# A change to a kernel

A Trainium2 kernel in Tile for eight cores. Each change is traced through the code before it is run; then its result is given, and at the end why.

## The inputs

From the reference program:

~~~python
D_MODEL = 2048
BATCH = 1
SEQ = 256
DEPTH = 1
HEAD_DIM = 64
N_NSA_HEADS = D_MODEL // (2 * HEAD_DIM)
N_NSA_KV = N_NSA_HEADS // 4
NSA_HPG = N_NSA_HEADS // N_NSA_KV
N_SB_HEADS = D_MODEL // (4 * HEAD_DIM)
N_FOX_HEADS = D_MODEL // (4 * HEAD_DIM)
MIX_WIDTH = (N_NSA_HEADS + N_SB_HEADS + N_FOX_HEADS) * HEAD_DIM
CMP_LEN = 32
CMP_STRIDE = 16
SLC_LEN = 64
SLC_TOPK = 8
WINDOW = 512
Q_BLOCK = 128
N_GROUPS = 4
EXPERTS_PER_GROUP = 4
N_EXPERTS = N_GROUPS * EXPERTS_PER_GROUP
INNER_TOPK = 2
D_FF_EXPERT = D_MODEL // 8
ALPHA = (2 * DEPTH) ** 0.25
BETA_INIT = (8 * DEPTH) ** -0.25
EPS = 1e-5
NEG_BIG = -1e30
SEL_BONUS = 1e6
NSA_Q_W = N_NSA_HEADS * HEAD_DIM
NSA_KV_W = N_NSA_KV * HEAD_DIM
SB_W = N_SB_HEADS * HEAD_DIM
FOX_W = N_FOX_HEADS * HEAD_DIM
PROJ_SIZES = (NSA_Q_W, NSA_KV_W, NSA_KV_W, NSA_KV_W, NSA_KV_W, NSA_KV_W, NSA_KV_W, 3 * N_NSA_HEADS, SB_W, SB_W, SB_W, FOX_W, FOX_W, FOX_W, N_FOX_HEADS)
V_PARTS = (2, 4, 6, 10, 13)
F32 = jnp.float32
~~~

## The kernel

This version passes the check below.

~~~python
import contextlib
import numpy as np
import ml_dtypes
from concourse import mybir, bass
BF = mybir.dt.bfloat16
F32 = mybir.dt.float32
ACT = mybir.ActivationFunctionType
ALU = mybir.AluOpType
AX = mybir.AxisListType
GROUP = [list(range(8))]
ALPHA = 2.0 ** 0.25
EPS = 1e-5
NEG = -1e30
CORES = ("core_a", "core_b", "hbm")
C_NQ, C_CK, C_CV, C_SK, C_SV, C_WK, C_WV, C_NG = 0, 1024, 1280, 1536, 1792, 2048, 2304, 2560
C_SBQ, C_SBK, C_SBV, C_FQ, C_FK, C_FV, C_FF = 2608, 3120, 3632, 4144, 4656, 5168, 5680
def input_shard_spec():
    return {
        "w_out": (None, None, CORES),
        "fox_forget_bias": (None, CORES),
        "norm_sb": (None, CORES),
        "norm_fox": (None, CORES),
        "expert_w_gate": (None, CORES, None, None),
        "expert_w_up": (None, CORES, None, None),
        "expert_w_down": (None, None, None, CORES),
    }
def _consts():
    p = np.arange(128)
    ident = np.eye(128)
    causal = np.where(p[None, :] > p[:, None], NEG, 0.0)
    strict_t = np.where(p[:, None] >= p[None, :], NEG, 0.0)
    u = (p[:, None] <= p[None, :]).astype(np.float64)
    nl = -(p[:, None] >= p[None, :]).astype(np.float64)
    t = np.arange(256).reshape(2, 128).T
    n = np.arange(16)
    cmask = np.where(16 * n[None, None, :] + 31 > t[:, :, None], NEG, 0.0)
    valid = 0.5 * (t >= 31)
    ak = np.zeros((128, 256))
    ak[:3] = np.arange(256)[None, :]
    ae = np.zeros((128, 16))
    ae[:3] = (16 * n + 31)[None, :]
    ae[:3, 15] = 0
    iota1 = np.tile(np.arange(1, 129)[None, :], (128, 1))
    cb = np.concatenate([ident, causal, strict_t, u, nl, cmask.reshape(128, 32), iota1, valid], axis=1)
    aug = np.concatenate([ak[:3], ae[:3]], axis=1)
    sl = np.zeros((8, 3, 1024), dtype=np.float64)
    own = np.zeros((8, 34))
    for c in range(8):
        for h in range(4):
            s = float(np.float32(2.0 ** (-8.0 * (4 * (c // 2) + h + 1) / 16)))
            for i in range(3):
                hi = float(np.asarray(s).astype(ml_dtypes.bfloat16))
                sl[c, i, h * 256:(h + 1) * 256] = hi
                s -= hi
        for e in range(2):
            own[c, e * 16 + 2 * c + e] = 1.0
        own[c, 32] = 1 - c % 2
        own[c, 33] = c % 2
    e3 = np.eye(3)
    return cb.astype(ml_dtypes.bfloat16), aug.astype(ml_dtypes.bfloat16), e3.astype(np.float32), sl.astype(ml_dtypes.bfloat16), own.astype(np.float32)
def kernel(tc, ins, outs):
    nc = tc.nc
    cb_np, aug_np, e3_np, sl_np, own_np = _consts()
    aug_d = nc.inline_tensor(aug_np, name="aug")
    e3_d = nc.inline_tensor(e3_np, name="e3")
    cb_d = nc.inline_tensor(cb_np, name="cb")
    sl_d = nc.inline_tensor(sl_np, name="slopes")
    own_d = nc.inline_tensor(own_np, name="ownm")
    V, S, T, G = nc.vector, nc.scalar, nc.tensor, nc.gpsimd
    D = nc.sync
    w_in = ins["w_in"][0].rearrange("(k p) c -> p k c", p=128)
    x_d = ins["x"][0]
    S.preload_act_table_set("natural_log_exp_and_others")
    pid = nc.sync.partition_id()
    grp = pid // 2
    par = pid % 2
    with contextlib.ExitStack() as st:
        pool = st.enter_context(tc.sbuf_pool(name="sb", bufs=1))
        pp = st.enter_context(tc.psum_pool(name="ps", bufs=2))
        st.enter_context(tc.manual_schedule(engines={mybir.EngineType.PE, mybir.EngineType.DVE, mybir.EngineType.Activation, mybir.EngineType.Pool}))
        def sb(shape, dt, name, tag=None):
            return pool.tile(shape, dt, name=name, tag=tag or name)
        def ps(shape, dt, tag):
            return pp.tile(shape, dt, name=tag, tag=tag)
        xs = sb([128, 2, 2048], BF, "xs", "big0")
        cb = sb([128, cb_np.shape[1]], BF, "cb")
        x_v = x_d.rearrange("(t p) c -> p t c", p=128)
        D.dma_start(out=xs[:, :, 0:1024], in_=x_v[:, :, 0:1024])
        D.dma_start(out=cb[:], in_=cb_d[:, :])
        D.dma_start(out=xs[:, :, 1024:2048], in_=x_v[:, :, 1024:2048])
        ident = cb[:, 0:128]
        causal = cb[:, 128:256]
        strict_t = cb[:, 256:384]
        cmask = cb[:, 640:672]
        iota1 = cb[:, 672:800]
        ub = cb[:, 384:512]
        cf = sb([128, 384], F32, "cf")
        ones2 = sb([128, 256], F32, "ones2")
        onesb = sb([128, 128], BF, "onesb")
        zb = sb([128, 512], BF, "zb")
        V.memset(zb[:], 0.0)
        def warm(n, N=256):
            wt = ps([128, 512], F32, "pp")
            for _ in range(n):
                T.matmul(wt[:, 0:N], zb[:, 0:128], zb[:, 0:N], start=True, stop=True)
        warm(18)
        validf = sb([128, 2], F32, "validf")
        epst = sb([128, 1], F32, "epst")
        G.memset(ones2[:, 0:128], 1.0)
        G.memset(ones2[:, 128:256], -1.0)
        G.memset(onesb[:], 1.0)
        G.memset(epst[:], EPS)
        G.tensor_copy(cf[:, 0:128], ident)
        G.tensor_copy(cf[:, 128:384], cb[:, 384:640])
        G.tensor_copy(validf[:], cb[:, 800:802])
        identf, f_u, f_nl = cf[:, 0:128], cf[:, 128:256], cf[:, 256:384]
        f_one, f_none = ones2[:, 0:128], ones2[:, 128:256]
        def wdma(t_ap, cols, off):
            D.dma_start(out=t_ap, in_=w_in[:, :, bass.ds(off, cols)])
        w_q = sb([128, 16, 256], BF, "w_q", "wq")
        wdma(w_q[:], 256, C_NQ + grp * 256)
        w_k = sb([128, 16, 64], BF, "w_k")
        wdma(w_k[:], 64, C_SK + par * 512 + grp * 64)
        qT = sb([67, 4, 256], BF, "qT")
        kT = sb([67, 256], BF, "kT")
        kcT = sb([67, 16], BF, "kcT")
        qF = sb([67, 256], BF, "qF")
        kF = sb([67, 256], BF, "kF")
        e3 = sb([67, 3], F32, "e3")
        G.memset(qF[64:67, :], 1.0)
        D.dma_start(out=qT[64:67].rearrange("p h t -> p (h t)"), in_=sl_d[bass.ds(pid, 1), :, :].rearrange("a r c -> (a r) c"))
        D.dma_start(out=kT[64:67, :], in_=aug_d[:, 0:256])
        D.dma_start(out=kcT[64:67, :], in_=aug_d[:, 256:272])
        D.dma_start(out=e3[64:67, :], in_=e3_d[:, :])
        w_v1 = sb([128, 16, 80], BF, "w_v1")
        wdma(w_v1[:, :, 0:64], 64, C_SV + par * 512 + grp * 64)
        wdma(w_v1[:, :, 64:76], 12, C_NG + grp * 12)
        wdma(w_v1[:, :, 76:77], 1, C_FF + pid)
        fb = sb([128, 1], BF, "fb")
        D.dma_start(out=fb[:], in_=ins["fox_forget_bias"][0].partition_broadcast(128))
        own = sb([128, 34], F32, "own")
        D.dma_start(out=own[:], in_=own_d[bass.ds(pid, 1), :].rearrange("a c -> (a c)").partition_broadcast(128))
        def wload2(off0, off1, name, tag):
            t = sb([128, 16, 128], BF, name, tag)
            wdma(t[:, :, 0:64], 64, off0)
            wdma(t[:, :, 64:128], 64, off1)
            return t
        posr = sb([32, 2, 64], BF, "posr")
        for i, s in enumerate("kv"):
            D.dma_start(out=posr[:, i, :], in_=ins["cmp_pos_" + s][0])
        w_c = wload2(C_CK + grp * 64, C_CV + grp * 64, "w_c", "wt0")
        cw1 = sb([128, 2, 16, 64], BF, "cw1")
        cw2 = sb([64, 2, 64], BF, "cw2")
        for i, s in enumerate("kv"):
            for half in range(2):
                D.dma_start(out=cw1[half * 64:half * 64 + 64, i, :, :],
                            in_=ins["cmp_w1_" + s][0, half * 16:half * 16 + 16].rearrange("l d e -> d l e"))
            D.dma_start(out=cw2[:, i, :], in_=ins["cmp_w2_" + s][0])
        w_sb = wload2(C_SBQ + pid * 64, C_SBK + pid * 64, "w_sb", "wt1")
        w_f = wload2(C_FQ + pid * 64, C_FK + pid * 64, "w_f", "wt2")
        w_v2 = sb([128, 16, 128], BF, "w_v2", "wt3")
        wdma(w_v2[:, :, 0:64], 64, C_SBV + pid * 64)
        wdma(w_v2[:, :, 64:128], 64, C_FV + pid * 64)
        ngc = sb([128, 1], BF, "ngc")
        D.dma_start(out=ngc[0:64, :], in_=ins["norm_sb"][0].rearrange("(p o) -> p o", o=1))
        D.dma_start(out=ngc[64:128, :], in_=ins["norm_fox"][0].rearrange("(p o) -> p o", o=1))
        ngr = sb([8, 128], BF, "ngr")
        D.dma_start(out=ngr[:], in_=ins["norm_nsa"][0].rearrange("(k p) -> k p", p=128))
        w_o = sb([128, 2, 8, 256], BF, "w_o")
        wo_d = ins["w_out"][0]
        D.dma_start(out=w_o[:, 0], in_=wo_d[0:1024].rearrange("(r p) c -> p r c", p=128))
        D.dma_start(out=w_o[0:64, 1], in_=wo_d[1024:1536].rearrange("(r p) c -> p r c", p=64))
        xo = sb([128, 2, 256], BF, "xo")
        D.dma_start(out=xo[:], in_=x_v[:, :, bass.ds(pid * 256, 256)])
        D.dma_start(out=w_o[64:128, 1], in_=wo_d[1536:2048].rearrange("(r p) c -> p r c", p=64))
        def gate_dma(t_ap, src_ap):
            G.tensor_copy(t_ap, src_ap)
        xT = sb([128, 16, 256], BF, "xT", "big1")
        for kq in range(4):
            pt = ps([128, 4, 256], BF, "pt")
            for j in range(4):
                k = kq * 4 + j
                for tt in range(2):
                    T.transpose(pt[:, j, tt * 128:(tt + 1) * 128], xs[:, tt, k * 128:(k + 1) * 128], ident)
            if kq % 2 == 0:
                V.tensor_copy(xT[:, kq * 4:kq * 4 + 4, :], pt[:])
            else:
                S.copy(xT[:, kq * 4:kq * 4 + 4, :], pt[:])
        def projT(w, M=128, c0=0):
            acc = ps([128, 256], F32, "pp")
            for k in range(16):
                T.matmul(acc[0:M, :], w[:, k, c0:c0 + M], xT[:, k, :], start=(k == 0), stop=(k == 15))
            return acc
        def qk_pair(w, qd, kd):
            a = projT(w)
            V.tensor_scalar(qd, a[0:64, :], 0.125, None, op0=ALU.mult)
            S.copy(kd, a[64:128, :])
        def projN(w, c0, N):
            acc = ps([128, 2, 256], F32, "pp")
            for tt in range(2):
                for k in range(16):
                    T.matmul(acc[:, tt, 0:N], xT[:, k, tt * 128:(tt + 1) * 128], w[:, k, c0:c0 + N], start=(k == 0), stop=(k == 15))
            return acc
        for i in range(2):
            a = projT(w_q, 128, i * 128)
            V.tensor_scalar(qT[0:64, 2 * i], a[0:64], 0.125, None, op0=ALU.mult)
            S.mul(qT[0:64, 2 * i + 1], a[64:128], 0.125)
        a = projT(w_k, 64)
        S.copy(kT[0:64], a[0:64])
        nm = sb([128, 2, 4], F32, "nm")
        rs = sb([128, 2, 4], F32, "rs")
        PTs = []
        def scores(pr):
            sA = ps([128, 2, 256], F32, "sc")
            sB = ps([128, 2, 128], F32, "sc")
            for h in range(2):
                hh = 2 * pr + h
                T.matmul(sA[:, h, :], qT[:, hh, 128:256], kT[:, :], start=True, stop=False)
                T.matmul(sA[:, h, 128:256], ident, causal, start=False, stop=True)
            for h in range(2):
                hh = 2 * pr + h
                T.matmul(sB[:, h, :], qT[:, hh, 0:128], kT[:, 0:128], start=True, stop=False)
                T.matmul(sB[:, h, :], ident, causal, start=False, stop=True)
            P = sb([128, 6, 128], BF, f"P{pr}")
            V.reduce_max(nm[:, 1, 2 * pr:2 * pr + 2], sA[:], axis=AX.X, negate=True)
            V.reduce_max(nm[:, 0, 2 * pr:2 * pr + 2], sB[:], axis=AX.X, negate=True)
            for h in range(2):
                hh = 2 * pr + h
                S.activation(P[:, 2 + 2 * h:4 + 2 * h, :].rearrange("p a b -> p (a b)"), sA[:, h, :], ACT.Exp, bias=nm[:, 1, hh:hh + 1], accum_out=rs[:, 1, hh:hh + 1])
            for h in range(2):
                hh = 2 * pr + h
                S.activation(P[:, h, :], sB[:, h, :], ACT.Exp, bias=nm[:, 0, hh:hh + 1], accum_out=rs[:, 0, hh:hh + 1])
            return P
        def ptrans(pr, P):
            ptp = ps([128, 6, 128], BF, "pt")
            for i in range(6):
                T.transpose(ptp[:, i, :], P[:, i, :], ident)
            PT = sb([128, 6, 128], BF, f"PT{pr}")
            V.tensor_copy(PT[:, 0:3], ptp[:, 0:3])
            S.copy(PT[:, 3:6], ptp[:, 3:6])
            return PT
        def pv(PT):
            po = ps([128, 2, 2, 64], F32, "po")
            for h in range(2):
                T.matmul(po[:, 0, h, :], PT[:, h, :], v1[:, 0, :], start=True, stop=True)
            for h in range(2):
                T.matmul(po[:, 1, h, :], PT[:, 2 + 2 * h, :], v1[:, 0, :], start=True, stop=False)
                T.matmul(po[:, 1, h, :], PT[:, 3 + 2 * h, :], v1[:, 1, :], start=False, stop=True)
            return po
        a = projN(w_v1, 0, 77)
        P0 = scores(0)
        v1 = sb([128, 2, 64], BF, "v1")
        gt = sb([128, 2, 12], F32, "gt")
        fz = sb([128, 2], F32, "fz")
        fa = sb([128, 2], F32, "fa")
        nlf = sb([128, 2], F32, "nlf")
        V.tensor_copy(v1[:], a[:, :, 0:64])
        S.activation(gt[:], a[:, :, 64:76], ACT.Exp, scale=-1.0)
        V.tensor_tensor(fz[:], a[:, :, 76], fb[:].to_broadcast([128, 2]), op=ALU.add)
        S.activation(fa[:], fz[:], ACT.Abs)
        S.activation(fa[:], fa[:], ACT.Exp, scale=-1.0)
        S.activation(fa[:], fa[:], ACT.Ln, bias=1.0)
        V.tensor_scalar(gt[:], gt[:], 1.0, None, op0=ALU.add)
        V.reciprocal(gt[:], gt[:])
        V.tensor_scalar(fz[:], fz[:], -1.0, 0.0, op0=ALU.mult, op1=ALU.max)
        V.tensor_tensor(nlf[:], fz[:], fa[:], op=ALU.add)
        posT = sb([128, 32], F32, "posT")
        pst = ps([128, 32], BF, "pt")
        T.transpose(pst[:], posr[:].rearrange("l i d -> l (i d)"), ident[0:32, 0:32])
        V.tensor_copy(posT[:], pst[:])
        x2 = sb([128, 2, 16, 16], BF, "x2")
        a = projT(w_c)
        av = a[:].rearrange("p (n l) -> p n l", l=16)
        P1 = scores(1)
        for i in range(2):
            src = slice(64 * i, 64 * i + 64)
            for half in range(2):
                V.tensor_tensor(x2[64 * half:64 * half + 64, i, 0:15, :], av[src, half:half + 15, :],
                                posT[src, 16 * half:16 * half + 16].unsqueeze(1).to_broadcast([64, 15, 16]), op=ALU.add)
        cps = ps([67, 256], F32, "po")
        n3 = [nlf[:, t_:t_ + 1].to_broadcast([128, 3]) for t_ in range(2)]
        T.matmul(cps[64:67, 0:128], n3[0], f_u, start=True, stop=True)
        T.matmul(cps[64:67, 128:256], n3[0], f_one, start=True, stop=False)
        T.matmul(cps[64:67, 128:256], n3[1], f_u, start=False, stop=True)
        c1 = sb([128, 3, 256], F32, "c1")
        cbh = sb([67, 3, 256], BF, "cbh")
        r3 = slice(64, 67)
        S.copy(c1[r3, 0], cps[r3])
        for i_ in range(3):
            G.tensor_copy(cbh[r3, i_], c1[r3, i_])
            if i_ < 2:
                G.tensor_tensor(c1[r3, i_ + 1], c1[r3, i_], cbh[r3, i_], op=ALU.subtract)
        G.tensor_scalar(c1[r3, 0], cbh[r3, 0], e3[r3, 0:1], None, op0=ALU.mult)
        G.tensor_scalar(c1[r3, 1], cbh[r3, 1], e3[r3, 1:2], None, op0=ALU.mult)
        G.tensor_scalar(c1[r3, 2], cbh[r3, 2], e3[r3, 2:3], None, op0=ALU.mult)
        G.tensor_tensor(c1[r3, 0], c1[r3, 0], c1[r3, 1], op=ALU.add)
        G.tensor_tensor(kF[r3], c1[r3, 0], c1[r3, 2], op=ALU.add)
        PTs.append(ptrans(0, P0))
        hps = ps([64, 2, 16], F32, "po")
        for i in range(2):
            for l in range(16):
                T.matmul(hps[:, i, 0:15], cw1[:, i, l, :], x2[:, i, 0:15, l], start=(l == 0), stop=(l == 15))
        hx = sb([64, 2, 15], F32, "hx")
        hg = sb([64, 2, 15], F32, "hg")
        hT = sb([64, 15], BF, "hT")
        hTv = sb([64, 4, 32], BF, "hTv")
        G.memset(hTv[:], 0.0)
        V.tensor_copy(hx[:], hps[:, :, 0:15])
        V.tensor_tensor(hg[:], hx[:], hx[:], op=ALU.mult)
        V.tensor_scalar(hg[:], hg[:], 0.044715, 1.0, op0=ALU.mult, op1=ALU.add)
        V.tensor_tensor(hg[:], hg[:], hx[:], op=ALU.mult)
        S.activation(hg[:], hg[:], ACT.Exp, scale=-2.0 * 0.7978845608028654)
        gtv = gt[:].rearrange("p t (h j) -> p t h j", j=3)
        gsel = sb([128, 2, 4], F32, "gsel")
        gsl2 = sb([128, 2, 4], F32, "gsl2")
        V.tensor_scalar(gsel[:], gtv[:, :, :, 1], own[:, 32:33], None, op0=ALU.mult)
        V.tensor_scalar(gsl2[:], gtv[:, :, :, 2], own[:, 33:34], None, op0=ALU.mult)
        V.tensor_tensor(gsel[:], gsel[:], gsl2[:], op=ALU.add)
        V.tensor_scalar(hg[:], hg[:], 1.0, None, op0=ALU.add)
        V.reciprocal(hg[:], hg[:])
        V.tensor_tensor(hT[:], hg[:, 0], hx[:, 0], op=ALU.mult)
        V.tensor_tensor(hTv[:, :, 0:15], hg[:, 1].unsqueeze(1).to_broadcast([64, 4, 15]), hx[:, 1].unsqueeze(1).to_broadcast([64, 4, 15]), op=ALU.mult)
        vc = sb([128, 4, 64], BF, "vc")
        G.memset(vc[:], 0.0)
        PTs.append(ptrans(1, P1))
        V.reciprocal(rs[:], rs[:])
        V.tensor_tensor(rs[:], rs[:], gsel[:], op=ALU.mult)
        qS = sb([64, 256], BF, "qS")
        kS = sb([64, 256], BF, "kS")
        qk_pair(w_sb, qS[:], kS[:])
        kps = ps([64, 16], F32, "po")
        vps = ps([128, 64], F32, "po")
        T.matmul(kps[:, 0:15], cw2[:, 0, :], hT[:], start=True, stop=True)
        T.matmul(vps[:], hTv[:].rearrange("p h n -> p (h n)"), cw2[:, 1, :], start=True, stop=True)
        V.tensor_copy(kcT[0:64, 0:15], kps[:, 0:15])
        for h in range(4):
            hp = slice(32 * h, 32 * h + 32)
            (V.tensor_copy if h % 2 else S.copy)(vc[hp, h, :], vps[hp, :])
        def zmm(t, final):
            T.matmul(t[:, 0:256], kS[:, 0:128], qS[:, :], start=True, stop=False)
            T.matmul(t[:, 0:128], ident, strict_t, start=False, stop=final)
            T.matmul(t[:, 256:384], kS[:, 128:256], qS[:, 128:256], start=True, stop=False)
            T.matmul(t[:, 256:384], ident, strict_t, start=False, stop=final)
        zA = ps([128, 384], F32, "sc")
        zmm(zA, True)
        sp = sb([128, 384], F32, "sp")
        sa = sb([128, 384], F32, "sa")
        S.activation(sa[:], zA[:], ACT.Abs)
        S.activation(sa[:], sa[:], ACT.Exp, scale=-1.0)
        S.activation(sa[:], sa[:], ACT.Ln, bias=1.0)
        on = sb([128, 2, 4, 64], F32, "on")
        for pr in range(2):
            po = pv(PTs[pr])
            hs = slice(2 * pr, 2 * pr + 2)
            V.tensor_tensor(on[:, :, hs], po[:], rs[:, :, hs].unsqueeze(3).to_broadcast([128, 2, 2, 64]), op=ALU.mult)
        sC = ps([128, 2, 4, 16], F32, "sc")
        for tt in range(2):
            for h in range(4):
                o = sC[:, tt, h, 0:15]
                T.matmul(o, qT[:, h, tt * 128:(tt + 1) * 128], kcT[:, 0:15], start=True, stop=False)
                T.matmul(o, ident, cmask[:, tt * 16:tt * 16 + 15], start=False, stop=True)
        cm = sb([128, 2, 4], F32, "cm")
        cs = sb([128, 2, 4], F32, "cs")
        ce = sb([128, 2, 4, 15], F32, "ce")
        pc = sb([128, 2, 4, 32], BF, "pc")
        G.memset(pc[:], 0.0)
        V.reduce_max(cm[:], sC[:, :, :, 0:15], axis=AX.X)
        V.tensor_tensor(ce[:], sC[:, :, :, 0:15], cm[:].unsqueeze(3).to_broadcast([128, 2, 4, 15]), op=ALU.subtract)
        S.activation(ce[:], ce[:], ACT.Exp)
        V.tensor_copy(pc[:, :, :, 0:15], ce[:])
        V.reduce_sum(cs[:], ce[:], axis=AX.X)
        V.reciprocal(cs[:], cs[:])
        V.tensor_tensor(cs[:], cs[:], gtv[:, :, :, 0], op=ALU.mult)
        V.tensor_tensor(cs[:], cs[:], validf[:].unsqueeze(2).to_broadcast([128, 2, 4]), op=ALU.mult)
        qk_pair(w_f, qF[0:64], kF[0:64])
        pcT = sb([128, 2, 128], BF, "pcT")
        ptc = ps([128, 2, 128], BF, "pt")
        for tt in range(2):
            T.transpose(ptc[:, tt, :], pc[:, tt].rearrange("p h n -> p (h n)"), ident)
        V.tensor_copy(pcT[:], ptc[:])
        poc = ps([128, 2, 4, 64], F32, "po")
        for tt in range(2):
            T.matmul(poc[:, tt].rearrange("p h d -> p (h d)"), pcT[:, tt, :], vc[:].rearrange("p h d -> p (h d)"), start=True, stop=True)
        obn = sb([128, 2, 256], BF, "obn")
        oc = sb([128, 2, 4, 64], F32, "oc")
        V.tensor_tensor(oc[:], poc[:], cs[:].unsqueeze(3).to_broadcast([128, 2, 4, 64]), op=ALU.mult)
        V.scalar_tensor_tensor(sp[:], zA[:], 0.0, sa[:], op0=ALU.max, op1=ALU.add)
        V.tensor_tensor(obn[:].rearrange("p t (h d) -> p t h d", h=4), oc[:], on[:], op=ALU.add)
        mine1a = sb([128, 2, 256], BF, "mine1a")
        ev1a = sb([128, 8, 2, 256], BF, "ev1a", "big2")
        mine1b = sb([128, 132], F32, "mine1b")
        mine1bb = mine1b[:, 0:128].bitcast(BF)
        st1 = mine1b[:, 128:132]
        ev1b = sb([128, 8, 132], F32, "ev1b")
        AG = "R p f -> S p R f"
        wgu = [sb([128, 16, 512], BF, f"wgu{e}") for e in range(2)]
        def egate(e, i, q, gate):
            gate_dma(wgu[e][0:1, 8 * q, 256 * i:256 * i + 1], gate)
        def eload(e, i, q):
            src = ins[("expert_w_gate", "expert_w_up")[i]][0, e].rearrange("(k p) c -> p k c", p=128)
            D.dma_start(out=wgu[e][:, 8 * q:8 * q + 8, 256 * i:256 * i + 256], in_=src[:, 8 * q:8 * q + 8])
        with tc.collective(replica_groups=GROUP, shared_outs=[ev1a[:], ev1b[:]], sems=2) as cc:
            zB = ps([128, 384], F32, "sc")
            T.matmul(zB[:, 0:256], kS[:, 0:128], qS[:, :], start=True, stop=False)
            T.matmul(zB[:, 0:128], ident, strict_t, start=False, stop=False)
            T.matmul(zB[:, 0:256], f_nl, sp[:, 0:256], start=False, stop=False)
            T.matmul(zB[:, 128:256], f_none, sp[:, 256:384], start=False, stop=True)
            T.matmul(zB[:, 256:384], kS[:, 128:256], qS[:, 128:256], start=True, stop=False)
            T.matmul(zB[:, 256:384], ident, strict_t, start=False, stop=False)
            T.matmul(zB[:, 256:384], f_nl, sp[:, 256:384], start=False, stop=True)
            pot = ps([128, 2, 256], BF, "pt")
            for ch in range(2):
                for tt in range(2):
                    T.transpose(pot[:, ch, tt * 128:(tt + 1) * 128], obn[:, tt, ch * 128:(ch + 1) * 128], ident)
            V.tensor_copy(mine1a[:], pot[:])
            inc = cc.remote_dma_broadcast_einops(ev1a[:].rearrange("p r t c -> p r (t c)"), mine1a[:].rearrange("p t c -> p (t c)"), remote_sem=cc.sems[0], repeat=AG)
            cc.wait_inc(cc.sems[0], inc, acquire=[ev1a[:]])
            pn = ps([128, 8], BF, "pt")
            T.transpose(pn[:], ngr[:], ident[0:8, 0:8])
            ngn = sb([128, 8], F32, "ngn")
            V.tensor_copy(ngn[:], pn[:])
            for k in range(8):
                G.tensor_scalar(w_o[:, 0, k], w_o[:, 0, k], ngn[:, k:k + 1], None, op0=ALU.mult)
            sF = ps([128, 384], F32, "sc")
            T.matmul(sF[:, 0:128], qF[:, 0:128], kF[:, 0:128], start=True, stop=False)
            T.matmul(sF[:, 0:128], ident, causal, start=False, stop=True)
            T.matmul(sF[:, 128:384], qF[:, 128:256], kF[:, :], start=True, stop=False)
            T.matmul(sF[:, 256:384], ident, causal, start=False, stop=True)
            fm = sb([128, 2], F32, "fm")
            fs = sb([128, 2], F32, "fs")
            PF = sb([128, 3, 128], BF, "PF")
            aT = sb([128, 384], BF, "aT")
            S.activation(aT[:], zB[:], ACT.Exp)
            V.reduce_max(fm[:, 1:2], sF[:, 128:384], axis=AX.X, negate=True)
            V.reduce_max(fm[:, 0:1], sF[:, 0:128], axis=AX.X, negate=True)
            S.activation(PF[:, 1:3, :].rearrange("p a b -> p (a b)"), sF[:, 128:384], ACT.Exp, bias=fm[:, 1:2], accum_out=fs[:, 1:2])
            S.activation(PF[:, 0, :], sF[:, 0:128], ACT.Exp, bias=fm[:, 0:1], accum_out=fs[:, 0:1])
            v2 = sb([128, 2, 128], BF, "v2")
            a = projN(w_v2, 0, 128)
            V.tensor_copy(v2[:], a[:, :, 0:128])
            pos_ = ps([128, 2, 64], F32, "po")
            T.matmul(pos_[:, 0, :], aT[:, 0:128], v2[:, 0, 0:64], start=True, stop=True)
            T.matmul(pos_[:, 1, :], aT[:, 128:256], v2[:, 0, 0:64], start=True, stop=False)
            T.matmul(pos_[:, 1, :], aT[:, 256:384], v2[:, 1, 0:64], start=False, stop=True)
            ptf = ps([128, 3, 128], BF, "pt")
            for i in range(3):
                T.transpose(ptf[:, i, :], PF[:, i, :], ident)
            PFT = sb([128, 3, 128], BF, "PFT")
            V.tensor_copy(PFT[:], ptf[:])
            ob = sb([128, 2, 128], BF, "ob")
            junk = sb([128, 64], F32, "junk")
            V.tensor_copy(ob[:, :, 0:64], pos_[:])
            for tt in range(2):
                S.activation(junk[:], ob[:, tt, 0:64], ACT.Square, scale=512.0 ** -0.5, accum_out=st1[:, tt * 2:tt * 2 + 1])
            pof = ps([128, 2, 64], F32, "po")
            T.matmul(pof[:, 0, :], PFT[:, 0, :], v2[:, 0, 64:128], start=True, stop=True)
            T.matmul(pof[:, 1, :], PFT[:, 1, :], v2[:, 0, 64:128], start=True, stop=False)
            T.matmul(pof[:, 1, :], PFT[:, 2, :], v2[:, 1, 64:128], start=False, stop=True)
            V.reciprocal(fs[:], fs[:])
            V.tensor_tensor(ob[:, :, 64:128], pof[:], fs[:].unsqueeze(2).to_broadcast([128, 2, 64]), op=ALU.mult)
            for tt in range(2):
                S.activation(junk[:], ob[:, tt, 64:128], ACT.Square, scale=512.0 ** -0.5, accum_out=st1[:, tt * 2 + 1:tt * 2 + 2])
            ngf = sb([128, 1], F32, "ngf")
            V.tensor_copy(ngf[:], ngc[:])
            pob = ps([128, 256], BF, "pt")
            for tt in range(2):
                T.transpose(pob[:, tt * 128:(tt + 1) * 128], ob[:, tt, :], ident)
            V.tensor_scalar(mine1bb, pob[:], ngf[:], None, op0=ALU.mult)
            inc = cc.remote_dma_broadcast_einops(ev1b[:], mine1b[:], remote_sem=cc.sems[1], repeat=AG)
            cc.wait_inc(cc.sems[1], inc, acquire=[ev1b[:]])
            egate(0, 0, 0, mine1bb[0:1, 0:1])
            egate(0, 0, 1, mine1bb[0:1, 0:1])
            egate(0, 1, 0, mine1bb[0:1, 0:1])
            egate(0, 1, 1, mine1bb[0:1, 0:1])
            egate(1, 0, 0, mine1bb[0:1, 0:1])
        gbr = sb([32, 128], BF, "gbr")
        gpk = sb([128, 2, 16], BF, "gpk")
        rgw = sb([128, 16, 4], BF, "rgw")
        rew = sb([128, 16, 16], BF, "rew")
        ow = sb([128, 2, 20], BF, "ow")
        rb = sb([128, 20], BF, "rb")
        lno = sb([128, 3, 256], BF, "lno")
        lgo = sb([2, 128], BF, "lgo")
        D.dma_start(out=rgw[:], in_=ins["router_group_w"][0].rearrange("(p k) c -> p k c", p=128))
        D.dma_start(out=rew[:], in_=ins["router_expert_w"][0].rearrange("(p k) c -> p k c", p=128))
        D.dma_start(out=gpk[:, 0, :], in_=ins["ln1_g"][0].rearrange("(p k) -> p k", p=128))
        D.dma_start(out=gpk[:, 1, :], in_=ins["ln1_b"][0].rearrange("(p k) -> p k", p=128))
        D.dma_start(out=lgo[:], in_=ins["ln1_g"][0, bass.ds(pid * 256, 256)].rearrange("(j p) -> j p", j=2))
        D.dma_start(out=ow[:, :, 0:4], in_=ins["router_group_w"][0, bass.ds(pid * 256, 256)].rearrange("(j p) c -> p j c", j=2))
        D.dma_start(out=ow[:, :, 4:20], in_=ins["router_expert_w"][0, bass.ds(pid * 256, 256)].rearrange("(j p) c -> p j c", j=2))
        D.dma_start(out=gbr[0:16, :], in_=ins["ln1_g"][0].rearrange("(k p) -> k p", p=128))
        D.dma_start(out=gbr[16:32, :], in_=ins["ln1_b"][0].rearrange("(k p) -> k p", p=128))
        D.dma_start(out=rb[:, 0:4], in_=ins["router_group_b"][0].partition_broadcast(128))
        D.dma_start(out=rb[:, 4:20], in_=ins["router_expert_b"][0].partition_broadcast(128))
        for i, nm_ in enumerate(("ln1_g", "ln1_b", "ln2_g")):
            D.dma_start(out=lno[:, i, :], in_=ins[nm_][0, bass.ds(pid * 256, 256)].partition_broadcast(128))
        gb2 = sb([2, 2048], BF, "gb2")
        D.dma_start(out=gb2[0:1, :], in_=ins["ln2_g"][0].unsqueeze(0))
        D.dma_start(out=gb2[1:2, :], in_=ins["ln2_b"][0].unsqueeze(0))
        ev1 = ev1b[:].bitcast(BF)
        for e, i, q in ((0, 0, 0), (0, 0, 1), (0, 1, 0), (0, 1, 1), (1, 0, 0)):
            eload(e, i, q)
        pgb = ps([128, 34], BF, "pt")
        T.transpose(pgb[:, 0:32], gbr[:], ident[0:32, 0:32])
        T.transpose(pgb[:, 32:34], lgo[:], ident[0:2, 0:2])
        gbb = sb([128, 2, 16], BF, "gbb")
        gof = sb([128, 2], F32, "gof")
        V.tensor_copy(gbb[:].rearrange("p i k -> p (i k)"), pgb[:, 0:32])
        V.tensor_copy(gof[:], pgb[:, 32:34])
        gpf = sb([128, 2, 16], F32, "gpf")
        rwf = sb([128, 20, 16], F32, "rwf")
        grw = sb([128, 2, 20, 16], F32, "grw")
        grs = sb([128, 2, 20], F32, "grs")
        owf = sb([128, 2, 20], F32, "owf")
        lnf = sb([128, 3, 256], F32, "lnf", "c1")
        G.tensor_copy(gpf[:], gpk[:])
        G.tensor_copy(rwf[:, 0:4], rgw[:].rearrange("p k c -> p c k"))
        G.tensor_copy(rwf[:, 4:20], rew[:].rearrange("p k c -> p c k"))
        for i in range(2):
            G.tensor_tensor(grw[:, i], rwf[:], gpf[:, i, :].unsqueeze(1).to_broadcast([128, 20, 16]), op=ALU.mult)
        G.tensor_tensor(owf[:], ow[:], gof[:].unsqueeze(2).to_broadcast([128, 2, 20]), op=ALU.mult)
        xoT = ps([128, 2, 256], BF, "pt")
        for j in range(2):
            for tt in range(2):
                T.transpose(xoT[:, j, tt * 128:(tt + 1) * 128], xo[:, tt, j * 128:(j + 1) * 128], ident)
        xa = sb([128, 2, 256], F32, "xa")
        S.mul(xa[:], xoT[:], ALPHA)
        nsum = sb([128, 4, 512], BF, "nsum")
        nsq = sb([128, 4, 512], BF, "nsq")
        e1 = ev1a[:].rearrange("p (g b) t c -> p g b (t c)", b=2)
        nsv = nsum[:].rearrange("p g (t c) -> p (g t) c", c=256)
        nqv = nsq[:].rearrange("p g (t c) -> p (g t) c", c=256)
        for q in range(2):
            gs = slice(2 * q, 2 * q + 2)
            V.tensor_tensor(nsum[:, gs], e1[:, gs, 0], e1[:, gs, 1], op=ALU.add)
            S.activation(nsq[:, gs], nsum[:, gs], ACT.Square, scale=1.0 / 32)
        warm(16)
        m0 = ps([128, 2, 256], F32, "pt")
        for j in range(2):
            for k in range(8):
                T.matmul(m0[:, j, :], w_o[:, 0, k, j * 128:(j + 1) * 128], nsv[:, k, :], start=(k == 0), stop=(k == 7))
        ssn = ps([128, 256], F32, "po")
        for k in range(8):
            T.matmul(ssn[:], onesb[:], nqv[:, k, :], start=(k == 0), stop=(k == 7))
        rinn = sb([128, 256], F32, "rinn")
        S.activation(rinn[:], ssn[:], ACT.Ln, bias=epst[:])
        S.activation(rinn[:], rinn[:], ACT.Exp, scale=-0.5)
        mine2 = [sb([128, 256], BF, f"mine2{t_}") for t_ in range(2)]
        ev2 = [sb([128, 8, 256], BF, f"ev2{t_}", ("cw1", "ev21")[t_]) for t_ in range(2)]
        mine3 = sb([128, 2, 26], F32, "mine3")
        ev3 = sb([128, 8, 52], F32, "ev3")
        ccol = sb([128, 2, 4, 2], F32, "ccol")
        crow = sb([2, 2, 512], BF, "crow")
        def wsums(e):
            pc_ = ps([128, 4, 2], F32, "po")
            for g4 in range(4):
                for k in range(16):
                    T.matmul(pc_[:, g4, :], wgu[e][:, k, g4 * 128:(g4 + 1) * 128], gbb[:, :, k], start=(k == 0), stop=(k == 15))
            V.tensor_copy(ccol[:, e], pc_[:])
        def wrows(e):
            pr_ = ps([2, 512], F32, "po")
            for g4 in range(4):
                T.transpose(pr_[:, g4 * 128:(g4 + 1) * 128], ccol[:, e, g4, :], identf)
            V.tensor_copy(crow[:, e, :], pr_[:])
        def bcast(dst, col):
            T.matmul(dst, col.to_broadcast([128, 128]), identf, start=True, stop=True)
        with tc.collective(replica_groups=GROUP, shared_outs=[ev2[0][:], ev2[1][:], ev3[:]], sems=3) as cc:
            rinv = sb([128, 4], F32, "rinv")
            V.reduce_sum(rinv[:], ev1b[:, :, 128:132].rearrange("p r s -> p s r"), axis=AX.X)
            S.activation(rinv[:], rinv[:], ACT.Ln, bias=epst[:])
            S.activation(rinv[:], rinv[:], ACT.Exp, scale=-0.5)
            rT = sb([128, 2, 256], F32, "rT")
            V.tensor_tensor(rT[:], m0[:], rinn[:].unsqueeze(1).to_broadcast([128, 2, 256]), op=ALU.mult)
            V.tensor_tensor(rT[:], rT[:], xa[:], op=ALU.add)
            V.reduce_sum(grs[:], grw[:], axis=AX.X)
            gb = ps([128, 40], F32, "po")
            T.matmul(gb[:], f_one, grs[:].rearrange("p i c -> p (i c)"), start=True, stop=True)
            GB = sb([128, 2, 20], F32, "GB")
            V.tensor_copy(GB[:, 0, :], gb[:, 0:20])
            V.tensor_tensor(GB[:, 1, :], gb[:, 20:40], rb[:], op=ALU.add)
            mj = []
            for j in range(2):
                m1 = ps([128, 256], F32, "sc")
                m2 = ps([128, 256], F32, "pp")
                for k in range(8):
                    T.matmul(m1[:], w_o[0:64, 1, k, j * 128:(j + 1) * 128], ev1[0:64, k, 0:256], start=(k == 0), stop=(k == 7))
                    T.matmul(m2[:], w_o[64:128, 1, k, j * 128:(j + 1) * 128], ev1[64:128, k, 0:256], start=(k == 0), stop=(k == 7))
                mj.append((m1, m2))
            rbc = ps([128, 2, 2, 128], F32, "po")
            for sg_ in range(2):
                for tt in range(2):
                    bcast(rbc[:, sg_, tt, :], rinv[:, tt * 2 + sg_:tt * 2 + sg_ + 1])
            rB = sb([128, 2, 256], F32, "rB", "on")
            S.copy(rB[:, 0], rbc[:, 0].rearrange("p t c -> p (t c)"))
            V.tensor_copy(rB[:, 1], rbc[:, 1].rearrange("p t c -> p (t c)"))
            tmp = sb([128, 2, 256], F32, "tmp", "oc")
            for j in range(2):
                m1, m2 = mj[j]
                V.tensor_tensor(tmp[:, 0], m1[:], rB[:, 0], op=ALU.mult)
                V.tensor_tensor(rT[:, j], rT[:, j], tmp[:, 0], op=ALU.add)
                V.tensor_tensor(tmp[:, 1], m2[:], rB[:, 1], op=ALU.mult)
                V.tensor_tensor(rT[:, j], rT[:, j], tmp[:, 1], op=ALU.add)
                S.mul(mine2[j][:], rT[:, j], gof[:, j:j + 1])
                inc = cc.remote_dma_broadcast_einops(ev2[j][:], mine2[j][:], remote_sem=cc.sems[j], repeat=AG)
                cc.wait_inc(cc.sems[j], inc, acquire=[ev2[j][:]])
            ptr = ps([128, 2, 256], F32, "pt")
            pl = ps([128, 2, 20], F32, "po")
            for j in range(2):
                for tt in range(2):
                    T.transpose(ptr[:, tt, j * 128:(j + 1) * 128], rT[:, j, tt * 128:(tt + 1) * 128], identf)
            for tt in range(2):
                for j in range(2):
                    T.matmul(pl[:, tt, :], rT[:, j, tt * 128:(tt + 1) * 128], owf[:, j, :], start=(j == 0), stop=(j == 1))
            r = sb([128, 2, 256], F32, "r")
            for tt in range(2):
                V.bn_stats(mine3[:, tt, 0:6], ptr[:, tt])
            V.tensor_copy(mine3[:, :, 6:26], pl[:])
            S.copy(r[:], ptr[:])
            inc = cc.remote_dma_broadcast_einops(ev3[:], mine3[:].rearrange("p t c -> p (t c)"), remote_sem=cc.sems[2], repeat=AG)
            cc.wait_inc(cc.sems[2], inc, acquire=[ev3[:]])
        wd_d = ins["expert_w_down"][0].rearrange("e (f p) c -> p e f c", p=128)
        wd = [sb([128, 4, 2, 256], BF, f"wd{q}", f"wt{q}") for q in range(4)]
        for i, q in ((0, 1), (1, 0), (1, 1)):
            egate(1, i, q, mine3[0:1, 0, 0:1])
            eload(1, i, q)
        for q in range(4):
            gate_dma(wd[q][0:1, 0, 0, 0:1], mine3[0:1, 0, 0:1])
            D.dma_start(out=wd[q][:], in_=wd_d[:, 4 * q:4 * q + 4])
        murow = sb([2, 256], BF, "murow")
        G4 = [(0, 0), (1, 0), (0, 1), (1, 1)]
        acc = []
        for e in range(2):
            acc.append([ps([128, 2, 256], F32, "pp"), ps([128, 2, 256], F32, "sc")])
        def gu(e, f, i, j, first):
            for r_ in range(8):
                c0 = i * 256 + f * 128
                T.matmul(acc[e][f][:, i, :], wgu[e][:, 2 * r_ + j, c0:c0 + 128], ev2[j][:, r_, :], start=(first and r_ == 0 and i == 0), stop=False)
        def corr(e, f):
            for i in range(2):
                c0 = i * 256 + f * 128
                T.matmul(acc[e][f][:, i, :], crow[:, e, c0:c0 + 128], murow[:], start=False, stop=(i == 1))
        for j in range(2):
            for i, f in G4:
                gu(0, f, i, j, j == 0)
        def ln_stats(ev, name, n):
            mv = sb([128, n, 2], F32, name + "mv")
            g = sb([128, n, 8, 6], F32, name + "g")
            V.tensor_copy(g[:], ev.rearrange("p r t c -> p t r c"))
            for tt in range(n):
                V.bn_aggr(mv[:, tt, :], g[:, tt].rearrange("p r c -> p (r c)"))
            rstd = sb([128, n], F32, name + "rstd")
            nmr = sb([128, n], F32, name + "nmr")
            lnv = sb([128, n], F32, name + "lnv")
            S.activation(lnv[:], mv[:, :, 1], ACT.Ln, bias=epst[:])
            S.activation(rstd[:], lnv[:], ACT.Exp, scale=-0.5)
            V.scalar_tensor_tensor(nmr[:], mv[:, :, 0], -1.0, rstd[:], op0=ALU.mult, op1=ALU.mult)
            return mv, lnv, rstd, nmr
        ev3v = ev3[:].rearrange("p r (t c) -> p r t c", t=2)
        mv, lnv, rstd, nmr = ln_stats(ev3v[:, :, :, 0:6], "l1", 2)
        ms = sb([128, 2, 2], F32, "ms")
        V.tensor_scalar(ms[:, :, 0], mv[:, :, 0], -1.0, None, op0=ALU.mult)
        S.activation(ms[:, :, 1], lnv[:], ACT.Exp, scale=0.5)
        lg = sb([128, 2, 20], F32, "lg")
        V.reduce_sum(lg[:], ev3v[:, :, :, 6:26].rearrange("p r t c -> p t c r"), axis=AX.X)
        for tt in range(2):
            V.scalar_tensor_tensor(lg[:, tt], lg[:, tt], rstd[:, tt:tt + 1], GB[:, 1, :], op0=ALU.mult, op1=ALU.add)
            V.scalar_tensor_tensor(lg[:, tt], GB[:, 0, :], nmr[:, tt:tt + 1], lg[:, tt], op0=ALU.mult, op1=ALU.add)
        gm = sb([128, 2], F32, "gm")
        oh = sb([128, 2, 4], F32, "oh")
        ge = sb([128, 2, 4], F32, "ge")
        gw = sb([128, 2], F32, "gw")
        V.reduce_max(gm[:], lg[:, :, 0:4], axis=AX.X)
        V.tensor_tensor(ge[:], lg[:, :, 0:4], gm[:].unsqueeze(2).to_broadcast([128, 2, 4]), op=ALU.subtract)
        V.tensor_scalar(oh[:], ge[:], 0.0, -1e30, op0=ALU.is_lt, op1=ALU.mult)
        S.activation(ge[:], ge[:], ACT.Exp)
        em = sb([128, 2, 4, 4], F32, "em")
        V.tensor_tensor(em[:], lg[:, :, 4:20].rearrange("p t (g e) -> p t g e", g=4), oh[:].unsqueeze(3).to_broadcast([128, 2, 4, 4]), op=ALU.add)
        m8 = sb([128, 2, 8], F32, "m8")
        emf = em[:].rearrange("p t g e -> p t (g e)")
        for tt in range(2):
            V.max(m8[:, tt, :], emf[:, tt])
        w2 = sb([128, 2, 2], F32, "w2")
        V.tensor_tensor(w2[:, :, 1], m8[:, :, 1], m8[:, :, 0], op=ALU.subtract)
        S.activation(w2[:, :, 1], w2[:, :, 1], ACT.Exp)
        S.preload_act_table_set("silu_and_others")
        ownv = own[:, 0:32].rearrange("p (a b) -> p a b", a=2)
        mk = sb([128, 2, 16], F32, "mk")
        V.tensor_tensor(mk[:], emf, m8[:, :, 1:2].to_broadcast([128, 2, 16]), op=ALU.is_ge)
        V.reduce_sum(gw[:], ge[:], axis=AX.X)
        V.tensor_scalar(w2[:, :, 0], w2[:, :, 1], 1.0, None, op0=ALU.add)
        V.tensor_tensor(gw[:], gw[:], w2[:, :, 0], op=ALU.mult)
        V.reciprocal(w2[:, :, 0], gw[:])
        V.tensor_tensor(w2[:, :, 1], w2[:, :, 1], w2[:, :, 0], op=ALU.mult)
        dw = sb([128, 2], F32, "dw")
        gx = sb([128, 2, 2, 16], F32, "gx")
        eq = sb([128, 2, 16], F32, "eq")
        rows = sb([128, 2, 3], F32, "rows")
        V.tensor_tensor(dw[:], w2[:, :, 0], w2[:, :, 1], op=ALU.subtract)
        for tt in range(2):
            V.tensor_scalar(eq[:, tt], emf[:, tt], m8[:, tt, 0:1], dw[:, tt:tt + 1], op0=ALU.is_equal, op1=ALU.mult)
            V.scalar_tensor_tensor(eq[:, tt], mk[:, tt], w2[:, tt, 1:2], eq[:, tt], op0=ALU.mult, op1=ALU.add)
        for e in range(2):
            V.tensor_tensor(gx[:, :, e, :], eq[:], ownv[:, e].unsqueeze(1).to_broadcast([128, 2, 16]), op=ALU.mult)
        V.reduce_sum(rows[:, :, 1:3], gx[:], axis=AX.X)
        V.tensor_tensor(rows[:, :, 1:3], rows[:, :, 1:3], rstd[:].unsqueeze(2).to_broadcast([128, 2, 2]), op=ALU.mult)
        V.tensor_copy(rows[:, :, 0], rstd[:])
        wsums(0)
        wsums(1)
        wrows(0)
        wrows(1)
        pms = ps([2, 256], F32, "pt")
        for tt in range(2):
            T.transpose(pms[:, tt * 128:(tt + 1) * 128], ms[:, tt, :], identf)
        V.tensor_copy(murow[:], pms[:])
        B3 = sb([128, 3, 256], F32, "B3")
        for i in range(3):
            pB = ps([128, 256], F32, ("pt", "po")[i % 2])
            for tt in range(2):
                bcast(pB[:, tt * 128:(tt + 1) * 128], rows[:, tt, i:i + 1])
            (S.copy if i % 2 else V.tensor_copy)(B3[:, i], pB[:])
        ev4t = [sb([128, 2, 8, 256], BF, f"ev4{e}", ("wq", "big2")[e]) for e in range(2)]
        ev4 = [[ev4t[e][:, f] for f in range(2)] for e in range(2)]
        with tc.collective(replica_groups=GROUP, shared_outs=[ev4t[0][:], ev4t[1][:]], sems=4) as cc:
            def finish_expert(e, f):
                corr(e, f)
                A = acc[e][f]
                sg = sb([128, 256], F32, f"sg{e}{f}", f"sg{f}")
                su = sb([128, 256], F32, f"su{e}{f}", f"su{f}")
                hid = sb([128, 256], BF, f"hid{e}{f}", f"hid{f}")
                V.tensor_tensor(sg[:], A[:, 0], B3[:, 0], op=ALU.mult)
                S.activation(sg[:], sg[:], ACT.Silu)
                V.tensor_tensor(su[:], A[:, 1], B3[:, 1 + e], op=ALU.mult)
                V.tensor_tensor(hid[:], su[:], sg[:], op=ALU.mult)
                s_ = cc.sems[2 * e + f]
                inc = cc.remote_dma_broadcast_einops(ev4[e][f], hid[:], remote_sem=s_, repeat=AG)
                cc.wait_inc(s_, inc, acquire=[ev4[e][f]])
            finish_expert(0, 0)
            finish_expert(0, 1)
            for f in range(2):
                for i in range(2):
                    for j in range(2):
                        gu(1, f, i, j, j == 0)
                finish_expert(1, f)
        S.preload_act_table_set("natural_log_exp_and_others")
        G.tensor_copy(lnf[:], lno[:])
        ho = sb([128, 2, 256], F32, "ho")
        for tt in range(2):
            G.tensor_scalar(ho[:, tt], r[:, tt], rstd[:, tt:tt + 1], nmr[:, tt:tt + 1], op0=ALU.mult, op1=ALU.add)
            G.tensor_tensor(ho[:, tt], ho[:, tt], lnf[:, 0], op=ALU.mult)
            G.tensor_tensor(ho[:, tt], ho[:, tt], lnf[:, 1], op=ALU.add)
        r2 = sb([128, 2, 256], F32, "r2")
        mine5 = [sb([128, 134], F32, f"mine5{t_}") for t_ in range(2)]
        ev5 = [sb([128, 8, 134], F32, f"ev5{t_}") for t_ in range(2)]
        y = [sb([128, 2048], BF, f"y{t_}", ("y0", "nsum")[t_]) for t_ in range(2)]
        od = outs[0][0].rearrange("(t p) c -> p t c", p=128)
        py = [ps([128, 256], F32, "po") for _ in range(2)]
        def down(e, f, tt):
            for rr in range(8):
                T.matmul(py[tt][:], ev4[e][f][:, rr, tt * 128:(tt + 1) * 128], wd[rr // 2][:, (rr % 2) * 2 + e, f, :],
                         start=(e == 0 and f == 0 and rr == 0), stop=(e == 1 and f == 1 and rr == 7))
        with tc.collective(replica_groups=GROUP, shared_outs=[ev5[0][:], ev5[1][:]], sems=2) as cc:
            def send5(tt):
                V.scalar_tensor_tensor(r2[:, tt], ho[:, tt], ALPHA, py[tt][:], op0=ALU.mult, op1=ALU.add)
                V.bn_stats(mine5[tt][:, 128:134], r2[:, tt])
                V.tensor_tensor(mine5[tt][:, 0:128].bitcast(BF), r2[:, tt], lnf[:, 2], op=ALU.mult)
                inc = cc.remote_dma_broadcast_einops(ev5[tt][:], mine5[tt][:], remote_sem=cc.sems[tt], repeat=AG)
                cc.wait_inc(cc.sems[tt], inc, acquire=[ev5[tt][:]])
            for e, f, tt in ((0, 0, 0), (0, 0, 1), (0, 1, 0), (0, 1, 1), (1, 0, 0), (1, 1, 0)):
                down(e, f, tt)
            send5(0)
            down(1, 0, 1)
            down(1, 1, 1)
            send5(1)
        ms2 = sb([128, 2, 2], F32, "ms2")
        mrow2 = sb([2, 2, 128], BF, "mrow2")
        rs2 = []
        pfs = {}
        def stats2(tt):
            mv2, lnv2, rstd2, _ = ln_stats(ev5[tt][:, :, 128:134].unsqueeze(2), f"l2{tt}", 1)
            rs2.append(rstd2)
            V.tensor_scalar(ms2[:, tt, 0:1], mv2[:, :, 0], -1.0, None, op0=ALU.mult)
            S.activation(ms2[:, tt, 1:2], lnv2[:], ACT.Exp, scale=0.5)
            pm2 = ps([2, 128], F32, "po")
            T.transpose(pm2[:], ms2[:, tt, :], identf)
            V.tensor_copy(mrow2[:, tt], pm2[:])
        def sums(tt, q):
            u = ev5[tt][:].bitcast(BF)[:, :, 0:256]
            c = slice(q * 512, q * 512 + 512)
            pf = ps([128, 512], F32, ("pp", "sc", "pt", "pp")[q])
            T.matmul(pf[:], ident, u[:, 2 * q:2 * q + 2, :], start=True, stop=False)
            T.matmul(pf[:], mrow2[:, tt], gb2[:, c], start=False, stop=True)
            pfs[tt, q] = pf
        def evac(tt, q):
            c = slice(q * 512, q * 512 + 512)
            if q % 2:
                V.tensor_scalar(y[tt][:, c], pfs[tt, q][:], rs2[tt][:, 0:1], None, op0=ALU.mult)
                D.dma_start(out=od[:, tt, c.start - 512:c.stop], in_=y[tt][:, c.start - 512:c.stop])
            else:
                S.mul(y[tt][:, c], pfs[tt, q][:], rs2[tt][:, 0:1])
        warm(24)
        stats2(0)
        for q in range(4):
            sums(0, q)
        evac(0, 0)
        evac(0, 1)
        stats2(1)
        evac(0, 2)
        evac(0, 3)
        for q in range(4):
            sums(1, q)
            evac(1, q)
~~~

## The check

Each version is built for the chip and then run in the instruction-level simulator with its race detector on. The run must end, and the outputs must be finite and agree with the reference within bounds. A version can fail by a data race, a semaphore race, a deadlock, NaN or inf, wrong values, a read of memory that it has not written, or a refusal by the build. The simulator fills memory that was never written with NaN and refuses most reads of bytes that still belong to an earlier tile. Tile gives a tile its slot at its first write; tiles of one tag take their slots in the order in which the code first writes them, while other ready work may be reordered; a deadlock over slots is found when the kernel is built.

## Change 1, to the kernel above

~~~diff
--- before.py
+++ after.py
@@ -106,6 +106,12 @@
         warm(18)
         validf = sb([128, 2], F32, "validf")
         epst = sb([128, 1], F32, "epst")
+        hTv = sb([64, 4, 32], BF, "hTv")
+        G.memset(hTv[:], 0.0)
+        vc = sb([128, 4, 64], BF, "vc")
+        G.memset(vc[:], 0.0)
+        pc = sb([128, 2, 4, 32], BF, "pc")
+        G.memset(pc[:], 0.0)
         G.memset(ones2[:, 0:128], 1.0)
         G.memset(ones2[:, 128:256], -1.0)
         G.memset(onesb[:], 1.0)
@@ -303,8 +309,6 @@
         hx = sb([64, 2, 15], F32, "hx")
         hg = sb([64, 2, 15], F32, "hg")
         hT = sb([64, 15], BF, "hT")
-        hTv = sb([64, 4, 32], BF, "hTv")
-        G.memset(hTv[:], 0.0)
         V.tensor_copy(hx[:], hps[:, :, 0:15])
         V.tensor_tensor(hg[:], hx[:], hx[:], op=ALU.mult)
         V.tensor_scalar(hg[:], hg[:], 0.044715, 1.0, op0=ALU.mult, op1=ALU.add)
@@ -320,8 +324,6 @@
         V.reciprocal(hg[:], hg[:])
         V.tensor_tensor(hT[:], hg[:, 0], hx[:, 0], op=ALU.mult)
         V.tensor_tensor(hTv[:, :, 0:15], hg[:, 1].unsqueeze(1).to_broadcast([64, 4, 15]), hx[:, 1].unsqueeze(1).to_broadcast([64, 4, 15]), op=ALU.mult)
-        vc = sb([128, 4, 64], BF, "vc")
-        G.memset(vc[:], 0.0)
         PTs.append(ptrans(1, P1))
         V.reciprocal(rs[:], rs[:])
         V.tensor_tensor(rs[:], rs[:], gsel[:], op=ALU.mult)
@@ -362,8 +364,6 @@
         cm = sb([128, 2, 4], F32, "cm")
         cs = sb([128, 2, 4], F32, "cs")
         ce = sb([128, 2, 4, 15], F32, "ce")
-        pc = sb([128, 2, 4, 32], BF, "pc")
-        G.memset(pc[:], 0.0)
         V.reduce_max(cm[:], sC[:, :, :, 0:15], axis=AX.X)
         V.tensor_tensor(ce[:], sC[:, :, :, 0:15], cm[:].unsqueeze(3).to_broadcast([128, 2, 4, 15]), op=ALU.subtract)
         S.activation(ce[:], ce[:], ACT.Exp)
@@ -419,8 +419,6 @@
             T.transpose(pn[:], ngr[:], ident[0:8, 0:8])
             ngn = sb([128, 8], F32, "ngn")
             V.tensor_copy(ngn[:], pn[:])
-            for k in range(8):
-                G.tensor_scalar(w_o[:, 0, k], w_o[:, 0, k], ngn[:, k:k + 1], None, op0=ALU.mult)
             sF = ps([128, 384], F32, "sc")
             T.matmul(sF[:, 0:128], qF[:, 0:128], kF[:, 0:128], start=True, stop=False)
             T.matmul(sF[:, 0:128], ident, causal, start=False, stop=True)
@@ -433,6 +431,8 @@
             S.activation(aT[:], zB[:], ACT.Exp)
             V.reduce_max(fm[:, 1:2], sF[:, 128:384], axis=AX.X, negate=True)
             V.reduce_max(fm[:, 0:1], sF[:, 0:128], axis=AX.X, negate=True)
+            for k in range(8):
+                V.tensor_scalar(w_o[:, 0, k], w_o[:, 0, k], ngn[:, k:k + 1], None, op0=ALU.mult)
             S.activation(PF[:, 1:3, :].rearrange("p a b -> p (a b)"), sF[:, 128:384], ACT.Exp, bias=fm[:, 1:2], accum_out=fs[:, 1:2])
             S.activation(PF[:, 0, :], sF[:, 0:128], ACT.Exp, bias=fm[:, 0:1], accum_out=fs[:, 0:1])
             v2 = sb([128, 2, 128], BF, "v2")
@@ -783,13 +783,15 @@
             pm2 = ps([2, 128], F32, "po")
             T.transpose(pm2[:], ms2[:, tt, :], identf)
             V.tensor_copy(mrow2[:, tt], pm2[:])
-        def sums(tt, q):
+        def ident_part(tt):
             u = ev5[tt][:].bitcast(BF)[:, :, 0:256]
-            c = slice(q * 512, q * 512 + 512)
-            pf = ps([128, 512], F32, ("pp", "sc", "pt", "pp")[q])
-            T.matmul(pf[:], ident, u[:, 2 * q:2 * q + 2, :], start=True, stop=False)
-            T.matmul(pf[:], mrow2[:, tt], gb2[:, c], start=False, stop=True)
-            pfs[tt, q] = pf
+            for q in range(4):
+                pf = ps([128, 512], F32, ("pp", "sc", "pt", "po")[q])
+                T.matmul(pf[:], ident, u[:, 2 * q:2 * q + 2, :], start=True, stop=False)
+                pfs[tt, q] = pf
+        def row_part(tt):
+            for q in range(4):
+                T.matmul(pfs[tt, q][:], mrow2[:, tt], gb2[:, q * 512:q * 512 + 512], start=False, stop=True)
         def evac(tt, q):
             c = slice(q * 512, q * 512 + 512)
             if q % 2:
@@ -797,15 +799,16 @@
                 D.dma_start(out=od[:, tt, c.start - 512:c.stop], in_=y[tt][:, c.start - 512:c.stop])
             else:
                 S.mul(y[tt][:, c], pfs[tt, q][:], rs2[tt][:, 0:1])
-        warm(24)
+        warm(10)
+        ident_part(0)
         stats2(0)
-        for q in range(4):
-            sums(0, q)
+        row_part(0)
         evac(0, 0)
         evac(0, 1)
+        ident_part(1)
         stats2(1)
         evac(0, 2)
         evac(0, 3)
+        row_part(1)
         for q in range(4):
-            sums(1, q)
             evac(1, q)
~~~

### Trace

**Step 1. The diff in order.**
- Hunk 1 moves the creation and zeroing of `hTv`, `vc` and `pc` to just after `warm(18)`. They are SBUF tiles with their own tags, and the memsets are on Pool.
- Hunks 2 to 4 remove those lines from their old places.
- Hunks 5 and 6 move the eight scalings of `w_o[:, 0, k]` by `ngn` from Pool to DVE, placed after the two `fm` maxima.
- Hunk 7 splits `sums` into `ident_part(tt)` (four start matmuls) and `row_part(tt)` (four closing matmuls). Tags for q = 0..3 go from `pp, sc, pt, pp` to `pp, sc, pt, po`.
- Hunk 8 changes `warm(24)` to `warm(10)` and reorders the tail: `ident_part(0)`, `stats2(0)`, `row_part(0)`, two evacuations, `ident_part(1)`, `stats2(1)`, two evacuations, `row_part(1)`, four evacuations.

**Step 2. The early memsets.** Does anything read these tiles before they are written, or write over the zeros wrongly? `hTv[:, :, 0:15]` is written later by DVE and column 15 onward keeps the zeros. `vc` gets its four diagonal blocks from `vc[hp, h, :]`. `pc[:, :, :, 0:15]` is written by `V.tensor_copy(pc[:, :, :, 0:15], ce[:])`. Each tag equals the name and is used once, and the pool has `bufs=1`, so no earlier tile must leave the slot. The SBUF total does not change. The names are bound in the same function scope before each use. The write-after-write from Pool to DVE or ACT is a tracked dependency. Nothing is lost here.

**Step 3. The scaling on DVE.** Are the operands legal? `w_o[:, 0, k]` is [128, 256] bf16 in SBUF, in place at exactly the same addresses, so input and output do not partly overlap. The scalar `ngn[:, k:k + 1]` is [128, 1] fp32 and starts at partition 0, like the data. The Trainium skill's VectorE page says a pointer scalar may have its own dtype, and also that a same-engine read of a just-written statistic needs a semaphore. `V.tensor_copy(ngn[:], pn[:])` is that producer; Tile generates the waits from its access history, and two reductions lie between as well.

Could the new DVE position form a cycle? The scalings need the `w_o` DMA and `ngn`. `ngn` needs `pn` from PE, which is issued before `sF`. The reductions need `sF`, also before. No PE instruction before the scalings needs a result after them. The reader, `T.matmul(m0[:, j, :], w_o[:, 0, k, ...` comes later and has a tracked dependency. Both engines compute the same product, so values stay the same.

**Step 4. Accumulation across the split.** Each `pf` is [128, 512] fp32 = 2048 bytes, one whole bank. `ident_part` starts the group with `start=True`, and `row_part` adds with `start=False`. Does any matmul between them clear the bits of such a bank? `T.transpose(pm2[:], ...)` writes another live tile, and two live PSUM tiles never share a bank. With separate banks, the sum `u + mrow2 * gb2` is unharmed. `mrow2[:, tt]` is written in `stats2(tt)`, before `row_part(tt)`. `rs2[tt]` is appended before the evacuations. The data flow is right if the slots allow it.

**Step 5. Slots of pp, sc and pt in the tail.** Every tag has two slots (`bufs=2`).
- pp: the `warm(10)` tile, then `pf(0,0)`, then `pf(1,0)`. The warm tile is finished when `pf(1,0)` comes, and `evac(0, 0)` also stands before `ident_part(1)`.
- sc: `pf(0,1)`, `pf(1,1)`, two tiles in two slots, the earlier accumulators having been read in `finish_expert`.
- pt: `pf(0,2)`, `pf(1,2)`, again two. `pf(0,2)` is still live when `pf(1,2)` is written, and the second slot holds it.

These three fit.

**Step 6. Slots of po.** The first writes in code order are:
1. `py[0]` and `py[1]`, both in use during the last collective.
2. `pf(0,3)` in `ident_part(0)`; it takes a slot once `send5(0)` has read `py[0]`.
3. `pm2` of `stats2(0)`; it takes the other once `send5(1)` has read `py[1]`.
4. `pf(1,3)` in `ident_part(1)`.
5. `pm2` of `stats2(1)`.

Items 2 and 3 are satisfied: both `send5` calls precede them and need nothing from the tail.

At item 4, who holds the slots? `pf(0,3)` is live, since its last reader is `evac(0, 3)`, written after `stats2(1)`. The first `pm2` is free after `V.tensor_copy(mrow2[:, tt], pm2[:])`. So `pf(1,3)` can only have that slot, and it keeps it until `evac(1, 3)`, the last line of the program.

At item 5, the live po tiles are `pf(0,3)` and `pf(1,3)`. Both slots are taken. The transpose into the second `pm2` must wait for one of:
- `evac(0, 3)`, which is `V.tensor_scalar(y[tt][:, c], pfs[tt, q][:], ...)` on DVE;
- `evac(1, 3)`, which needs `row_part(1)`, which needs `mrow2[:, 1]`, which comes from this very `pm2`.

The second is a closed loop at once. The first remains.

**Step 7. Can `evac(0, 3)` run before `stats2(1)` finishes?** Its data is ready: `row_part(0)` and `rs2[0]` are done. Its place on DVE decides. The code says `tc.manual_schedule(engines={... PE, ... DVE, ... Activation, ... Pool})`, entered on the `ExitStack` that spans the kernel, so DVE takes its instructions in written order. In that order `stats2(1)` puts `V.tensor_copy(mrow2[:, tt], pm2[:])` in front of `evac(0, 3)`. That copy waits for the PE transpose, the transpose waits for a po slot, and the slot waits for `evac(0, 3)` behind the copy. The loop closes: PE transpose → po slot → DVE `evac(0, 3)` → DVE copy → PE transpose.

Does another rule for choosing the slot help? If `pf(1,3)` had to take `pf(0,3)`'s slot in rotation, its matmul would itself wait on `evac(0, 3)`, behind a copy that needs a later PE instruction; the cycle only starts one tile earlier.

In the version before, `sums` used `pp` for q = 3, so po carried only the `pm2` tiles there, and the second found a free slot.

**Step 8. The remaining places.** `evac(0, 2)` on ACT needs only `pf(0,2)` and `rs2[0]`. `y[tt]` and the output DMAs keep their slices. `warm(10)` only shortens a filler whose result nobody reads. No fault is added by these.

**Step 9. Weighing.** Steps 2 to 5 leave no race and no wrong value. Step 6 with step 7 gives three tiles of tag po that must be live together with two slots, and the release stands behind the waiter on an engine kept in written order. This does not depend on timing. The only doubt is whether the manual schedule would let `evac(0, 3)` move ahead, and its listing of DVE speaks against that. The forecast is a slot deadlock found when the kernel is built.

Verdict before the run: it deadlocks (chance of passing: 4 in 100).

### Result

The version deadlocked.

~~~text
concourse.bass_interp.DeadlockException: Deadlock detected!
Tile po_1523 (needed by I-1524, InstMatmult from kernel.py::784) is waiting for a slot of tag 'po' (without tag= or offset=, a tile's tag is its name) of pool 'ps' (bufs=2); all of that tag's slots are held by po_1479, po_1509.
If the tiles on a line above must be live at the same time, raise bufs= for their tag or give some of them another tag.
Core 0, ins I-1525, InstTensorCopy from kernel.py::785 deadlocked waiting for instruction I-1524, InstMatmult from kernel.py::784 to complete in instruction I-1525
Core 0, ins I-1527, InstTensorScalarPtr from kernel.py::798 deadlocked waiting for instruction I-1525, InstTensorCopy from kernel.py::785 to start in instruction I-1527
Core 0, ins I-1528, InstDMACopy from kernel.py::799 deadlocked waiting for instruction I-1527, InstTensorScalarPtr from kernel.py::798 to complete in instruction I-1528
Core 0, ins I-1529, InstMatmult from kernel.py::794 deadlocked waiting for instruction I-1525, InstTensorCopy from kernel.py::785 to complete in instruction I-1529
Core 0, ins I-1529, InstMatmult from kernel.py::794 deadlocked waiting for instruction I-1524, InstMatmult from kernel.py::784 to start in instruction I-1529
Core 0, ins I-1530, InstMatmult from kernel.py::794 deadlocked waiting for instruction I-1525, InstTensorCopy from kernel.py::785 to complete in instruction I-1530
Core 0, ins I-1530, InstMatmult from kernel.py::794 deadlocked waiting for instruction I-1529, InstMatmult from kernel.py::794 to start in instruction I-1530
Core 0, ins I-1531, InstMatmult from kernel.py::794 deadlocked waiting for instruction I-1530, InstMatmult from kernel.py::794 to start in instruction I-1531
Core 0, ins I-1532, InstMatmult from kernel.py::794 deadlocked waiting for instruc
~~~

## Trying a fix

Steps 6 and 7 found this fault: po_1523 is the second `pm2`, I-1524 its transpose, po_1479 and po_1509 the two `pf` of q = 3, and I-1525 the DVE copy ahead of I-1527, `evac(0, 3)`. `pm2` needs another tag, with a free slot.

~~~diff
--- before.py
+++ after.py
@@ -781,5 +781,5 @@
             V.tensor_scalar(ms2[:, tt, 0:1], mv2[:, :, 0], -1.0, None, op0=ALU.mult)
             S.activation(ms2[:, tt, 1:2], lnv2[:], ACT.Exp, scale=0.5)
-            pm2 = ps([2, 128], F32, "po")
+            pm2 = ps([2, 128], F32, "pp")
             T.transpose(pm2[:], ms2[:, tt, :], identf)
             V.tensor_copy(mrow2[:, tt], pm2[:])
~~~

Tag po then carries only `py[0]`, `py[1]`, `pf(0,3)` and `pf(1,3)`. In pp come the warm tile, `pf(0,0)`, the first `pm2`, `pf(1,0)` and the second `pm2`. Before the last two, the first `pm2` has been copied and `evac(0, 0)` needs nothing later, so both slots come free. The PSUM total stays at eight banks. The remaining risk is a fault in the moved scalings or memsets, hidden by the build failure. Chance of passing: 93 in 100.

The patched version passed the check.

The pass confirms that a free `pp` slot for `pm2` ends the wait, with the change's order kept; the patched version was not run on a chip. It cures the fault. Given up is slack in `pp`: the second `pm2` now depends on `evac(0, 0)`. "Tag po then carries only" four tiles holds for the tail alone: `pB` used `po` earlier. By the same count, moving `evac(0, 2)` and `evac(0, 3)` before `stats2(1)` would also free the slot, though this was not run. Both must move, because the output DMA in `evac(0, 3)` also reads the columns of `y[0]` that `evac(0, 2)` writes.

## Why change 1 failed

The rule is the message's own slot line, together with the code's `tc.manual_schedule` over PE and DVE: a tile's first write needs a free slot of its tag, and on an engine kept in written order an instruction that frees one cannot overtake an earlier instruction that waits for that write. Here the write is the transpose on PE, and the DVE copy that waits for it stands ahead of `evac(0, 3)`. In the kernel before the change, q = 3 used `pp` and each `sums(1, q)` came after `evac(0, 3)`.

The build stops while the instructions are being ordered, so no program exists and nothing reaches a chip.

The trace in hindsight. Steps 6 and 7 decided it, and both hold. The result settles step 9's doubt whether `evac(0, 3)` might move ahead on DVE: it did not. Step 5's count for `pp`, `sc` and `pt` fits the message, which complains of `po` alone; the patched version adds both `pm2` tiles to `pp` and still fits. The failing build could not show the scaling of `w_o` on DVE and the early memsets, held sound in steps 2 and 3. The patched version contains them and passed, though no run tested them alone.

To carry over. When an accumulation is split so that its tile stays live across other work, count the live tiles of each PSUM tag at every new first write against bufs, and check that the instruction releasing a slot that this write needs does not stand, on an engine kept in written order, behind the write itself or behind an instruction that depends on it.
